# A change to a kernel

A Trainium2 kernel in raw Bass. Each change is traced through the code before it is run; then its result is given, and at the end why.

## The inputs

From the reference program:

~~~python
D_MODEL = 1024
BATCH = 1
SEQ = 512
DEPTH = 1
EPS = 1e-6
D_MIX = D_MODEL
RET_HEADS = 4
RET_DK = 128
RET_DV = 128
RET_WIDTH = RET_HEADS * RET_DV
RET_CHUNK = 128
RET_ROPE_THETA = 10000.0
DIFF_HEADS = 4
DIFF_DH = 64
DIFF_DV = 2 * DIFF_DH
DIFF_WIDTH = DIFF_HEADS * DIFF_DV
Q_BLOCK = 128
ROPE_THETA = 500000.0
ROT_DIM = DIFF_DH // 4
RET_Q = RET_HEADS * RET_DK
RET_K = RET_HEADS * RET_DK
RET_V = RET_HEADS * RET_DV
RET_G = RET_WIDTH
DIFF_Q = DIFF_HEADS * 2 * DIFF_DH
DIFF_K = DIFF_HEADS * 2 * DIFF_DH
DIFF_V = DIFF_HEADS * DIFF_DV
SPLITS = [RET_Q, RET_K, RET_V, RET_G, DIFF_Q, DIFF_K, DIFF_V]
D_IN_PROJ = sum(SPLITS)
N_EXPERTS = 32
TOP_K = 4
D_FF = D_MODEL
SWIGLU_LIMIT = 7.0
SWIGLU_ALPHA = 1.702
MOE_BLOCK = 128
kernel_name = "hybrid_retention_diffattn_moe_encoder"
~~~

The reference program's inputs, by name, type and shape:

~~~text
x: float32 [1, 512, 1024]
positions: int32 [1, 512]
norm1_w: float32 [1, 1024]
w_in: float32 [1, 1024, 3584]
ret_log_decay_fwd: float32 [1, 4]
ret_log_decay_bwd: float32 [1, 4]
ret_norm_w: float32 [1, 512]
q_norm_w: float32 [1, 64]
k_norm_w: float32 [1, 64]
lambda_q1: float32 [1, 64]
lambda_k1: float32 [1, 64]
lambda_q2: float32 [1, 64]
lambda_k2: float32 [1, 64]
diff_norm_w: float32 [1, 128]
w_out: float32 [1, 1024, 1024]
norm2_w: float32 [1, 1024]
w_router: float32 [1, 1024, 32]
b_router: float32 [1, 32]
w1: float32 [1, 32, 1024, 2048]
b1: float32 [1, 32, 2048]
w2: float32 [1, 32, 1024, 1024]
b2: float32 [1, 32, 1024]
~~~

## The kernel

This version passes the check below. Parts that the changes do not touch are left out, as marked.

~~~python
from contextlib import ExitStack
import concourse.bass as bass
from concourse import mybir
import numpy as np
P = 128
D = 1024
T = 512
NB = T // P
KD = D // P
HEADS = 4
DV = 128
DH = 64
ROT = DH // 4
NF8 = ROT // 2
NE = 32
TOPK = 4
W = 512
EPS = 1e-6
LIMIT = 7.0
ALPHA = 1.702
LAMBDA_INIT = 0.2
RING = 12
# ... lines 23 to 28 stand in the diff
ORDER = [0, 3, 5, 4, 1, 2]
FRONT_LOADS = [3, 3, 3, 0, 0, 0]
DIST = 896
PK = {}
_at = 0
for _n, _w in (("n1w", KD), ("n2w", KD), ("retw", HEADS), ("diffw", 1), ("invcol", 1), ("inv8", NF8), ("ldf", HEADS),
# ... lines 35 to 38 left out
GROUPS = [("Qd", 2048), ("Kd", 2560), ("Vd", 3072), ("Vr", 1024), ("G", 1536), ("Qr", 0), ("Kr", 512)]
TWO_PI = 2 * np.pi
C1 = 6.28125
C2 = float(np.float32(np.round((TWO_PI - C1) * 2**17) / 2**17))
# ... lines 43 to 49 stand in the diff
    ctx = ExitStack()
    with ctx:
        def sb(name, shape, dt=f32):
            return ctx.enter_context(nc.sbuf_tensor(name, shape, dt))
        def sem(name):
            return ctx.enter_context(nc.semaphore(name))
        ring = sb("ring", [P, RING, SLOT])
        X = sb("X", [P, NB, D])
# ... lines 58 to 61 left out
        ident = sb("ident", [P, P])
        before = sb("before", [P, P])
# ... lines 64 to 69 left out
        def tiny(*shape):
            n = int(np.prod(shape))
            a = small[:, small_used[0]:small_used[0] + n]
            small_used[0] += n
            if len(shape) == 2:
                a = a.rearrange("p (a b) -> p a b", a=shape[0])
            if len(shape) == 3:
                a = a.rearrange("p (a b c) -> p a b c", a=shape[0], b=shape[1])
            return a
        ssx, msx, rsx = tiny(2 * NB), tiny(2 * NB), tiny(2 * NB)
        ssq, msq, rsq = tiny(2, 32), tiny(2, 32), tiny(2, 32)
        negmax, rowsum, rowinv, lamc = tiny(32), tiny(32), tiny(32), tiny(16)
        sso, mso, rso = tiny(2, 16), tiny(2, 16), tiny(2, 16)
# ... lines 83 to 96 stand in the diff
            if len(split) == 2:
                return a.rearrange("p (a b) -> p a b", a=split[0])
            if len(split) == 3:
                return a.rearrange("p (a b c) -> p a b c", a=split[0], b=split[1])
            return a
# ... lines 102 to 126 left out
        qdT = slots(7, 1, HEADS)
        kdT = slots(8, 1, HEADS)
        vd = slots(9, 1, NB)
        mixT = slots(8, 2, KD)
        vr = slots(10, 1, NB)
# ... lines 132 to 150 stand in the diff
        ring_in = [sem(f"ring_in{s}") for s in range(RING)]
        consts, consts0 = sem("consts"), sem("consts0")
        dve, act_own = sem("dve_chain"), sem("act_chain")
        sq_x, ms_x, sd_x, rs_x, xs_ready, xT_done, hT_ready = (sem(n) for n in (
            "sq_x", "ms_x", "sd_x", "rs_x", "xs_ready", "xT_done", "hT_ready"))
        red_ready, trig_ready, dexp_in, dexp_ready, lam_in, lam_exp = (sem(n) for n in (
            "red_ready", "trig_ready", "dexp_in", "dexp_ready", "lam_in", "lam_exp"))
        proj_done, proj_evac, sq_used, ms_q, sd_q, qk_ready = (sem(n) for n in (
            "proj_done", "proj_evac", "sq_used", "ms_q", "sd_q", "qk_ready"))
        qkT_done, qkT_evac, rot_done, rope_done = (sem(n) for n in ("qkT_done", "qkT_evac", "rot_done", "rope_done"))
        sc_done, max_ready, exp_done, comb_done, aT_done, aT_evac, av_done, o_evac, o_sq = (sem(n) for n in (
            "sc_done", "max_ready", "exp_done", "comb_done", "aT_done", "aT_evac", "av_done", "o_evac", "o_sq"))
        ms_o, sd_o, o_ready, mixT_done, mixT_ready = (sem(n) for n in ("ms_o", "sd_o", "o_ready", "mixT_done", "mixT_ready"))
        sig_g, st_done, std_ready, yv_done, y_evac, y_sq = (sem(n) for n in (
            "sig_g", "st_done", "std_ready", "yv_done", "y_evac", "y_sq"))
        op_done, res_ready, h2_ready, h2T_done, h2T_ready, lg_done, lg_ready = (sem(n) for n in (
            "op_done", "res_ready", "h2_ready", "h2T_done", "h2T_ready", "lg_done", "lg_ready"))
# ... lines 168 to 181 stand in the diff
        def bank(b, a=0, n=W):
            return ps[:, b, a:a + n]
        def wide(b):
            return ps[:, b:b + 2, :]
        def spread(ap, n):
            return ap.unsqueeze(len(ap.shape)).to_broadcast(list(ap.shape) + [n])
# ... lines 188 to 194 left out
        def pair(s):
            return ring[:, s:s + 2, :].rearrange("p s (k n) -> p (s k) n", n=W)
        def over_count(eng):
            return eng.value_load(over_at[0:1, MAX_OVER:MAX_OVER + 1], min_val=0, max_val=MAX_OVER)
        def further(eng, one_pass):
            eng.wait_ge(over_ready, 1)
            n_over = over_count(eng)
            with eng.If(n_over > 0):
                with eng.Fori(0, n_over) as j:
                    at = eng.value_load(over_at[0:1, bass.ds(j, 1)], min_val=0, max_val=MAX_CHUNK * NE - 1)
                    e = eng.value_load(over_e[0:1, bass.ds(j, 1)], min_val=0, max_val=NE - 1)
                    one_pass(j + NE, e, at)
        block = ctx.enter_context(nc.Block())
        @block.sync
        def _(sp):
            for b in range(NB):
                sp.dma_start(X[:, b, :], x_v[b]).then_inc(x_in[b], 16)
            for g, (_, c) in enumerate(GROUPS):
                if g >= 3:
                    sp.wait_ge(proj_done, 4 * (g - 2))
                sp.dma_start(pair(2 * (g % 3)), w_in_v[:, :, c:c + W]).then_inc(ring_in[2 * (g % 3)], 16)
            for n in range(2):
                sp.wait_ge(proj_done, 4 * (5 + n))
                sp.dma_start(pair(2 + 2 * n), w_out_v[:, :, n * W:(n + 1) * W]).then_inc(ring_in[2 + 2 * n], 16)
            def load(e, c):
# ... lines 220 to 223 left out
                sp.dma_start(pair(2 * ORDER[c]), src.rearrange("a p k n -> p (a k) n")).then_inc(ring_in[2 * ORDER[c]], 16)
            for c in range(CHUNKS):
                s = ORDER[c]
                if c == 0:
                    sp.wait_ge(proj_done, 4 * 7)
                if s == 3:
                    sp.wait_ge(mixT_done, NB)
                    sp.wait_ge(sc_done, 2 * NB * HEADS)
                if s == 4:
                    sp.wait_ge(op_done, 2 * NB)
                if s == 5:
                    sp.wait_ge(yv_done, NB * HEADS)
                    sp.wait_ge(o_ready, 2)
                if s == 1:
                    sp.wait_ge(op_done, 2 * NB)
                load(0, c)
            def weights(n, e):
                for c in range(CHUNKS):
                    if c in (0, 2):
                        sp.wait_ge(chunk_used, 2 * n + (c // 2 - 1))
                    elif c < 4:
                        sp.wait_ge(up_done, 4 * n + (c - 3))
                    else:
                        sp.wait_ge(down_done, 2 * n + (c - 5))
                    load(e, c)
# ... lines 249 to 257 stand in the diff
        def _(pool):
            nc.gpsimd.memset(ident[:, :], 0.0).then_inc(consts0, 1)
            nc.gpsimd.memset(before[:, :], 1.0).then_inc(consts0, 1)
            nc.gpsimd.memset(swap[:, :], 0.0).then_inc(consts0, 1)
            nc.gpsimd.memset(ones[:, :], 1.0).then_inc(consts0, 1)
            pool.wait_ge(consts0, 4)
            nc.gpsimd.affine_select(out=ident[:, :], in_=ident[:, :], compare_op=ALU.not_equal, fill=1.0, base=0,
                                    pattern=[[-1, P]], channel_multiplier=1).then_inc(consts, 1)
            nc.gpsimd.affine_select(out=before[:, :], in_=before[:, :], compare_op=ALU.is_gt, fill=0.0, base=0,
                                    pattern=[[1, P]], channel_multiplier=-1).then_inc(consts, 1)
            nc.gpsimd.affine_select(out=swap[:, :], in_=swap[:, :], compare_op=ALU.not_equal, fill=-1.0, base=-DH,
                                    pattern=[[-1, P]], channel_multiplier=1).then_inc(consts0, 1)
            pool.wait_ge(consts0, 5)
            nc.gpsimd.affine_select(out=swap[:, :], in_=swap[:, :], compare_op=ALU.not_equal, fill=1.0, base=DH,
                                    pattern=[[-1, P]], channel_multiplier=1).then_inc(consts, 1)
            nc.gpsimd.iota(iota_s[:, :], pattern=[[1, P]], base=0, channel_multiplier=0,
# ... lines 274 to 281 stand in the diff
                pool.sem_inc(fetches, 1)
# ... lines 283 to 295 stand in the diff
            def link(ins):
                own[0] += 1
                ins.then_inc(act_own, 1)
                act.wait_ge(act_own, own[0])
            act.dma_start(par_sb[:, :], par).then_inc(par_in, 16)
            act.dma_start(pos_sb, pos).then_inc(pos_in, 16)
            act.dma_start(wr_sb[:, :, :], w_router.rearrange("a (k p) e -> p (a k) e", p=P)).then_inc(wr_in, 16)
            for b in range(NB):
                act.wait_ge(x_in[b], 16)
                nc.scalar.activation(sqs, X[:, b, :], ACT.Square, accum_out=ssx[:, b:b + 1]).then_inc(sq_x, 1)
# ... lines 306 to 311 left out
                nc.scalar.activation(xs[:, b % 2, :], X[:, b, :], ACT.Copy, scale=rsx[:, b:b + 1]).then_inc(xs_ready, 1)
# ... lines 313 to 315 left out
            nc.scalar.activation(cs_row[:, :, :], red[:, :, T:NANG], ACT.Sin).then_inc(trig_ready, 1)
# ... lines 317 to 320 left out
            def evac(j):
# ... lines 322 to 325 left out
                if name in ("Qd", "Kd"):
# ... lines 327 to 329 left out
                    nc.scalar.activation(sqs[:, (j % 2) * W:(j % 2 + 1) * W], src, ACT.Square).then_inc(proj_evac, 1)
                elif name in ("Qr", "Kr"):
# ... lines 332 to 334 left out
                    nc.scalar.activation(qsb[:, j % 2, :], src, ACT.Copy,
                                         scale=1.0 if name == "Qr" else P ** -0.5).then_inc(proj_evac, 1)
                else:
                    dst = {"Vd": vd, "Vr": vr, "G": gg}[name]
# ... lines 339 to 347 left out
            for g, dst in enumerate((qdT, kdT)):
                for i in range(NB):
                    act.wait_ge(qkT_done, 4 * g + i + 1)
                    nc.scalar.activation(dst[:, :, i * P:(i + 1) * P],
                                         bank(3 + i).rearrange("p (h t) -> p h t", h=HEADS), ACT.Copy,
                                         scale=DH ** -0.5 if g == 0 else 1.0).then_inc(qkT_evac, 1)
            def a_out(u):
# ... lines 355 to 357 left out
                nc.scalar.activation(aT[:, u % 2, :], bank(7), ACT.Copy).then_inc(aT_evac, 1)
            def o_out(i):
                act.wait_ge(av_done, HEADS * (i + 1))
# ... lines 361 to 363 left out
                nc.scalar.activation(sqs[:, 0:W], bank(2), ACT.Square).then_inc(o_evac, 1)
# ... lines 365 to 383 left out
            for i in range(NB):
                act.wait_ge(yv_done, NB * HEADS)
                if i == 0:
                    act.wait_ge(comb_done, NB * HEADS)
                nc.scalar.activation(yrow[:, i, :], bank(2 + i), ACT.Copy)
                if i >= 2:
                    act.wait_ge(y_sq, i - 1)
                nc.scalar.activation(sqs[:, (i % 2) * W:(i % 2 + 1) * W], bank(2 + i), ACT.Square).then_inc(y_evac, 1)
# ... lines 392 to 398 stand in the diff
                act.wait_ge(sq_x, NB + b + 1)
                act.wait_ge(ms_x, NB + b + 1)
                nc.scalar.activation(msx[:, NB + b:NB + b + 1], msx[:, NB + b:NB + b + 1], ACT.Sqrt).then_inc(sd_x, 1)
                act.wait_ge(rs_x, NB + b + 1)
                nc.scalar.activation(h2[:, b, :], X[:, b, :], ACT.Copy, scale=rsx[:, NB + b:NB + b + 1]).then_inc(h2_ready, 1)
            for b in range(NB):
                act.wait_ge(h2_ready, b + 1)
                act.dma_start(h2_v[b], h2[:, b, :]).then_inc(h2_stored, 16)
            act.wait_ge(ev_in, 1)
            nc.scalar.activation(ev, ev, ACT.Exp).then_inc(ev_ready, 1)
# ... lines 409 to 441 stand in the diff
            own = [0]
            def link(ins):
                own[0] += 1
                ins.then_inc(dve, 1)
                v.wait_ge(dve, own[0])
            TS, TT, STT = nc.vector.tensor_scalar, nc.vector.tensor_tensor, nc.vector.scalar_tensor_tensor
            def norm_x(b, k):
                v.wait_ge(sq_x, k + 1)
                TS(msx[:, k:k + 1], ssx[:, k:k + 1], 1.0 / D, EPS, ALU.mult, ALU.add).then_inc(ms_x, 1)
                v.wait_ge(sd_x, k + 1)
                nc.vector.reciprocal(rsx[:, k:k + 1], msx[:, k:k + 1]).then_inc(rs_x, 1)
            def norm_T(b):
# ... lines 454 to 456 left out
                TT(hT[:, :, b * P:(b + 1) * P], wide(2 * b).rearrange("p s (k t) -> p (s k) t", t=P),
                   spread(pcols("n1w"), P), ALU.mult).then_inc(hT_ready, 1)
# ... lines 459 to 464 left out
            v.wait_ge(consts, 5)
# ... lines 466 to 470 left out
            for s, shift in enumerate((0.0, 0.25)):
# ... lines 472 to 479 left out
                ins = TS(r, r, PI_LOW, -PI_LOW, ALU.min, ALU.max)
                if s:
                    ins.then_inc(red_ready, 1)
                else:
                    link(ins)
            for h in range(HEADS):
                link(TS(dtmp, dist, 0.0, pcols("ldb")[:, h:h + 1], ALU.min, ALU.mult))
                link(TS(decay[:, h, :], dist, 0.0, pcols("ldf")[:, h:h + 1], ALU.max, ALU.mult))
                ins = TT(decay[:, h, :], decay[:, h, :], dtmp, ALU.subtract)
# ... lines 489 to 509 left out
            def qk_rest(g):
# ... lines 511 to 513 left out
                for i in range(NB):
                    cell = r[:, i, :].rearrange("p (a c) -> p a c", a=8)
# ... lines 516 to 545 left out
            def rope(r):
                q = r % 2
                dst = (qrT if r < 4 else krT)[:, r % 4, :]
# ... lines 549 to 598 left out
            for k, half in enumerate((1, 0)):
                for i in range(NB):
                    t = 4 * k + i
                    v.wait_ge(mixT_done, t + 1)
                    src = bank(6 + t % 2).rearrange("p (h t) -> p h t", h=HEADS)
                    dst = mixT[:, 4 * half:4 * half + 4, i * P:(i + 1) * P]
                    if half:
                        TS(dst, src, dw, None, ALU.mult).then_inc(mixT_ready, 1)
                    else:
                        TT(dst, src, spread(pcols("retw"), P), ALU.mult).then_inc(mixT_ready, 1)
            def h2_T(b):
# ... lines 610 to 612 left out
                TT(h2T[:, b % 2, :].rearrange("p (k t) -> p k t", k=KD),
                   wide(4 + 2 * (b % 2)).rearrange("p s (k t) -> p (s k) t", t=P),
                   spread(pcols("n2w"), P), ALU.mult).then_inc(h2T_ready, 1)
            def choose(b):
                v.wait_ge(lg_done, b + 1)
                TT(logits[:, b, :], bank(b, 0, NE), pcols("brt"), ALU.add).then_inc(lg_ready, 1)
# ... lines 619 to 621 left out
            for b in range(NB):
                for s in range(2):
                    w = 2 * b + s
                    v.wait_ge(op_done, w + 1)
                    cell = X[:, b, s * W:(s + 1) * W]
                    TT(cell, bank(w % 4), cell, ALU.add).then_inc(res_ready, 1)
# ... lines 628 to 634 left out
            nc.vector.tensor_copy(topf, idx8[:, :, :]).then_inc(ev_in, 1)
            v.wait_ge(ev_in, 1)
            iota_e = iota_s[:, 0:NE].unsqueeze(1).to_broadcast([P, NB, NE])
            for k in range(TOPK):
                at = topf[:, :, k:k + 1].to_broadcast([P, NB, NE])
                if k == 0:
# ... lines 641 to 666 stand in the diff
                ins = TS(posm[:, c, :, :], eq.rearrange("p b e -> p e b"), -1.0 - CAP * c, None, ALU.add)
                if c == MAX_CHUNK - 1:
                    ins.then_inc(pos_ready, 1)
# ... lines 670 to 687 stand in the diff
                if t >= 2 or not first:
                    v.wait_ge(act_ready, 4 * n + (t - 1))
                TT(ub[:, t % 2, :].rearrange("p (m t) -> p m t", t=CAP), ps[:, t, 0:4 * CAP].rearrange("p (m t) -> p m t", t=CAP),
                   spread(b1_sb[:, bass.ds(e, 1), 4 * t:4 * t + 4].rearrange("p a m -> p (a m)"), CAP), ALU.add
                   ).then_inc(ub_ready, 1)
                glu, lin = ub[:, t % 2, 0:2 * CAP], ub[:, t % 2, 2 * CAP:4 * CAP]
                v.wait_ge(ub_ready, 4 * n + (t + 1))
                TS(glu, glu, LIMIT, None, ALU.min).then_inc(glu_ready, 1)
                TS(lin, lin, LIMIT, -LIMIT, ALU.min, ALU.max).then_inc(lin_ready, 1)
                v.wait_ge(lin_ready, 4 * n + (t + 1))
                STT(lin, lin, 1.0, glu, ALU.add, ALU.mult).then_inc(gl_ready, 1)
                v.wait_ge(gl_ready, 4 * n + (t + 1))
# ... lines 700 to 751 stand in the diff
                link(TS(key, iota_s[:, 0:NE], 1.0 + NE * c, None, ALU.add))
                link(STT(key, bank(1, NB * NE, NE), float(CAP * c), key, ALU.is_gt, ALU.mult))
            keys = over_key.rearrange("p c e -> p (c e)")
# ... lines 755 to 759 left out
            link(TS(over_some, over_top, 0.0, None, ALU.is_gt))
            link(nc.vector.reduce_sum(over_n, over_some, AX.X))
            link(nc.vector.tensor_copy(over_at[:, MAX_OVER:MAX_OVER + 1], over_n))
# ... lines 763 to 789 stand in the diff
            pe.wait_ge(consts, 5)
            for b in range(NB):
                pe.wait_ge(xs_ready, b + 1)
                for k in range(KD):
                    t = TR(bank(2 * b + k // 4, (k % 4) * P, P), xs[:, b % 2, k * P:(k + 1) * P], ident[:, :])
# ... lines 795 to 813 left out
            def rotate(r):
                pe.wait_ge(proj_evac, 20 + r + 1)
                MM(bank(r % 2), swap[:, :], qsb[:, r % 2, :], start=True, stop=True).then_inc(rot_done, 1)
# ... lines 817 to 943 left out
            for b in range(NB):
                for c in range(b + 1):
                    m = MM(bank(1, b * NE, NE), (before if c == b else ones)[:, :], mask[:, c, :],
                           start=c == 0, stop=c == b)
# ... lines 948 to 968 stand in the diff
            def up(n, q, r):
                t, j = divmod(r, 4)
                c = 2 * (t // 2) + j // 2
                if r % 8 == 0:
                    weights(n, c)
                    if r == 0:
                        pe.wait_ge(htE_ready, n + 1)
                if r % 8 == 2:
                    weights(n, c)
                col = (2 * (t % 2) + j % 2) * P
                for k in range(KD):
                    m = MM(bank(t, j * CAP, CAP), pair(2 * ORDER[c])[:, k, col:col + P],
                           htE[:, q, k * CAP:(k + 1) * CAP], start=k == 0, stop=k == KD - 1)
                if j == 3:
# ... lines 983 to 1061 stand in the diff
           w_out, norm2_w, w_router, b_router, w1, b1, w2, b2):
    import concourse.bacc as bacc
    from concourse.bass_utils import run_bass_kernel_spmd as run
    def rows(a):
        return np.broadcast_to(np.asarray(a).reshape(1, -1), (P, np.asarray(a).size))
# ... lines 1067 to 1069 left out
    par = np.concatenate([
        np.asarray(norm1_w).reshape(KD, P).T, np.asarray(norm2_w).reshape(KD, P).T,
        np.asarray(ret_norm_w).reshape(HEADS, P).T, np.asarray(diff_norm_w).reshape(1, P).T,
        np.concatenate([inv_ret, inv_ret]).reshape(P, 1), rows(inv_diff),
        rows(ret_log_decay_fwd), rows(ret_log_decay_bwd), rows(q_norm_w), rows(k_norm_w),
# ... lines 1075 to 1082 stand in the diff
    aps = {n: nc.dram_tensor(f"in_{n}", a.shape, mybir.dt.from_np(a.dtype), kind="ExternalInput").ap()
# ... lines 1084 to 1089 stand in the diff
~~~

## The check

Each version is built for the chip and then run in the instruction-level simulator with its race detector on. The run must end, and the outputs must be finite and agree with the reference within bounds. A version can fail by a data race, a semaphore race, a deadlock, NaN or inf, wrong values, a read of memory that it has not written, or a refusal by the build. The simulator fills memory that was never written with NaN and refuses most reads of bytes that still belong to an earlier tile.

## Change 1, to the kernel above

~~~diff
--- before.py
+++ after.py
@@ -23,6 +23,7 @@
 SLOT = 2048
 CAP = 96
 MAX_CHUNK = -(-T // CAP)
+ASSIGNED = T * TOPK
 MAX_OVER = 24
 CHUNKS = 6
 W1_COLS = [0, D, W, D + W]
@@ -43,7 +44,7 @@
 C3 = float(np.float32(TWO_PI - C1 - C2))
 MAGIC = 1.5 * 2.0**23
 PI_LOW = 3.1415925
-def build_layer(nc, x, w_in, w_out, w_router, w1, b1t, w2, b2t, par, pos, h2_rows, out):
+def build_layer(nc, x, w_in, w_out, w_router, w1, b1t, w2, b2, par, pos, h2_rows, y_rows, out):
     f32, i32, u32 = mybir.dt.float32, mybir.dt.int32, mybir.dt.uint32
     f32r = mybir.dt.float32r
     ALU, ACT, AX = mybir.AluOpType, mybir.ActivationFunctionType, mybir.AxisListType
@@ -83,14 +84,14 @@
         lamt, lam2, neglam, dw = tiny(2), tiny(2), tiny(1), tiny(1)
         top8, topf, ev, gate4, esum = tiny(NB, 8), tiny(NB, 8), tiny(NB, TOPK), tiny(NB, TOPK), tiny(NB)
         idx8 = sb("idx8", [P, NB, 8], u32)
-        gate_y = tiny(1)
-        gate_s = tiny(2)
+        token_row = tiny(NB)
+        place_id, vacant = tiny(1), tiny(1)
         over_top = tiny(MAX_OVER)
         over_n = tiny(1)
         over_some = tiny(MAX_OVER)
         over_at = sb("over_at", [P, MAX_OVER + 1], i32)
         over_e = sb("over_e", [P, MAX_OVER], i32)
-        place_idx = sb("place_idx", [P, 2], u32)
+        place_idx, place_row = sb("place_idx", [P, 2], u32), sb("place_row", [P, 2], u32)
         arena = sb("arena", [P, 15872])
         def cut(at, n, *split):
             a = arena[:, at:at + n]
@@ -132,19 +133,20 @@
         gg = slots(11, 1, NB)
         posm = cut(0, MAX_CHUNK * NE * NB, MAX_CHUNK, NE, NB)
         b1_sb = cut(768, NE * 16, NE, 16)
-        b2_sb = cut(1280, NE * KD, NE, KD)
-        idgate = cut(1536, NE * NB * 2, NE, NB, 2)
+        gatesT = arena[0:NE, 1280:1280 + T]
         logits, mask = cut(1792, NB * NE, NB, NE), cut(1920, NB * NE, NB, NE)
         eq, gts = cut(2048, NB * NE, NB, NE), cut(2176, NB * NE, NB, NE)
-        over_key = cut(2048, (MAX_CHUNK - 1) * NE, MAX_CHUNK - 1, NE)
+        over_key = cut(2304, (MAX_CHUNK - 1) * NE, MAX_CHUNK - 1, NE)
         ub, sg = cut(2304, 8 * CAP, 2, 4 * CAP), cut(3072, 4 * CAP, 2, 2 * CAP)
         actT = cut(3456, KD * CAP, KD, CAP)
-        ybT = cut(6144, KD * CAP, KD, CAP)
-        htE = cut(6912, 2 * KD * CAP, 2, KD * CAP)
-        onehot = cut(8448, NB * CAP, NB, CAP)
+        b2_sb = arena[0:NE, 6144:6144 + D]
+        htE = cut(7168, 2 * KD * CAP, 2, KD * CAP)
+        onehot = cut(8704, NB * CAP, NB, CAP)
+        tokens = cut(10112, NE * NB * 2, NE, NB, 2)
+        choice = cut(2304, NB * NE, NB, NE)
+        yrows = arena[0:CAP, 9088:9088 + D]
         hrow = HT[0:CAP, 0:2 * D].rearrange("p (q d) -> p q d", q=2)
-        cmat = sb("cmat", [CAP, 2, T], f32r)
-        yhi, ylo = sb("yhi", [CAP, D], f32r), sb("ylo", [CAP, D], f32r)
+        chosen = ring.rearrange("p s c -> p (s c)")[:, 0:NB * TOPK * D].rearrange("p (b k d) -> p b k d", b=NB, k=TOPK)
         ps = ctx.enter_context(nc.psum_tensor("ps", [P, 8, W], f32))
         x_in = [sem(f"x_in{b}") for b in range(NB)]
         par_in, pos_in, wr_in, b1_in, b2_in = sem("par_in"), sem("pos_in"), sem("wr_in"), sem("b1_in"), sem("b2_in")
@@ -168,14 +170,18 @@
         ev_in, ev_ready, mask_ready, rank_done, pos_ready, h2_stored = (sem(n) for n in (
             "ev_in", "ev_ready", "mask_ready", "rank_done", "pos_ready", "h2_stored"))
         over_ready = sem("over_ready")
-        b_in, gate_ready, fetches = sem("b_in"), sem("gate_ready"), sem("fetches")
+        b_in, fetches, tokens_ready = sem("b_in"), sem("fetches"), sem("tokens_ready")
+        y_stored = [sem(f"y_stored{q}") for q in range(2)]
+        gts_ready, gT_done, gT_ready, bias_done, bias_added = (sem(n) for n in (
+            "gts_ready", "gT_done", "gT_ready", "bias_done", "bias_added"))
+        all_stored, vacant_ready = sem("all_stored"), sem("vacant_ready")
+        chosen_in = [sem(f"chosen_in{b}") for b in range(NB)]
         row_in = [sem(f"row_in{q}") for q in range(2)]
         (hot_ready, idx_done, idx_ready, hrT_done, htE_ready, up_done, ub_ready, glu_ready, lin_ready, gl_ready,
-         sg_ready, act_ready, chunk_used, down_done, yb_ready, yT_done, yhi_ready, y_ready, ct_done, c_ready, cmb_done,
-         cmb_added, out_done) = (sem(n) for n in (
+         sg_ready, act_ready, chunk_used, down_done, y_ready, sum_ready, out_done) = (sem(n) for n in (
              "hot_ready", "idx_done", "idx_ready", "hrT_done", "htE_ready", "up_done", "ub_ready", "glu_ready",
-             "lin_ready", "gl_ready", "sg_ready", "act_ready", "chunk_used", "down_done", "yb_ready", "yT_done",
-             "yhi_ready", "y_ready", "ct_done", "c_ready", "cmb_done", "cmb_added", "out_done"))
+             "lin_ready", "gl_ready", "sg_ready", "act_ready", "chunk_used", "down_done", "y_ready", "sum_ready",
+             "out_done"))
         def pcols(name):
             a, b = PK[name]
             return par_sb[:, a:b]
@@ -249,9 +255,12 @@
             with sp.Fori(1, NE) as n:
                 weights(n, n)
             further(sp, lambda n, e, at: weights(n, e))
-            n_over = over_count(sp)
-            for b in range(NB):
-                sp.wait_ge(cmb_added, 8 * n_over + (8 * (NE - 1) + 2 * (b + 1)))
+            sp.wait_ge(all_stored, 1)
+            for b in range(NB):
+                sp.dma_start(chosen[:, b, :, :], y_rows[b * P * TOPK:(b + 1) * P * TOPK, :].rearrange(
+                    "(p k) d -> p k d", k=TOPK)).then_inc(chosen_in[b], 16)
+            for b in range(NB):
+                sp.wait_ge(sum_ready, TOPK * (b + 1))
                 sp.dma_start(out_v[b], X[:, b, :]).then_inc(out_done, 16)
             sp.wait_ge(out_done, 16 * NB)
         @block.gpsimd
@@ -274,8 +283,12 @@
                            allow_small_or_imprecise_dtypes=True).then_inc(consts, 1)
             nc.gpsimd.iota(dist, pattern=[[1, DIST]], base=-(T - P), channel_multiplier=-1,
                            allow_small_or_imprecise_dtypes=True).then_inc(consts, 1)
-            pool.wait_ge(yv_done, NB * HEADS)
-            nc.gpsimd.iota(idgate[:, :, :, 0], pattern=[[0, NE], [P, NB]], base=0, channel_multiplier=1,
+            nc.gpsimd.iota(place_id, pattern=[[0, 1]], base=0, channel_multiplier=1,
+                           allow_small_or_imprecise_dtypes=True).then_inc(consts, 1)
+            nc.gpsimd.iota(token_row, pattern=[[TOPK * P, NB]], base=-ASSIGNED, channel_multiplier=TOPK,
+                           allow_small_or_imprecise_dtypes=True).then_inc(consts, 1)
+            pool.wait_ge(mixT_done, 2 * NB)
+            nc.gpsimd.iota(tokens[:, :, :, 0], pattern=[[0, NE], [P, NB]], base=0, channel_multiplier=1,
                            allow_small_or_imprecise_dtypes=True).then_inc(consts, 1)
             def fetch(n, q):
                 pool.wait_ge(idx_ready, n + 1)
@@ -283,13 +296,29 @@
                 nc.gpsimd.indirect_dma_start(hrow[:, q, :], None, h2_rows,
                                              bass.IndirectOffsetOnAxis(ap=place_idx[0:CAP, q:q + 1], axis=0)
                                              ).then_inc(row_in[q], 16)
+            def put(n, q):
+                pool.wait_ge(y_ready, n + 1)
+                pool.sem_inc(fetches, 1)
+                nc.gpsimd.indirect_dma_start(y_rows, bass.IndirectOffsetOnAxis(ap=place_row[0:CAP, q:q + 1], axis=0),
+                                             yrows, None).then_inc(y_stored[q], 16)
             pool.wait_ge(h2_stored, 16 * NB)
             fetch(0, 0)
+            fetch(1, 1)
             with pool.Fori(0, NE // 2 - 1) as i:
-                fetch(2 * i + 1, 1)
+                put(2 * i, 0)
                 fetch(2 * i + 2, 0)
-            fetch(NE - 1, 1)
-            further(pool, lambda n, e, at: fetch(n, 0))
+                put(2 * i + 1, 1)
+                fetch(2 * i + 3, 1)
+            put(NE - 2, 0)
+            put(NE - 1, 1)
+            def over_pass(n, e, at):
+                fetch(n, 0)
+                put(n, 0)
+            further(pool, over_pass)
+            n_over = over_count(pool)
+            pool.wait_ge(y_stored[0], 16 * n_over + 8 * NE)
+            pool.wait_ge(y_stored[1], 8 * NE)
+            pool.sem_inc(all_stored, 1)
         @block.scalar
         def _(act):
             own = [0]
@@ -392,7 +421,7 @@
             act.wait_ge(ms_o, 2)
             nc.scalar.activation(mso[:, 1, :], mso[:, 1, :], ACT.Sqrt).then_inc(sd_o, 1)
             act.dma_start(b1_sb, b1t.rearrange("p (e n) -> p e n", e=NE)).then_inc(b_in, 16)
-            act.dma_start(b2_sb, b2t.rearrange("p (e n) -> p e n", e=NE)).then_inc(b_in, 16)
+            act.dma_start(b2_sb, b2.rearrange("a e d -> (a e) d")).then_inc(b_in, 16)
             for b in range(NB):
                 act.wait_ge(res_ready, 2 * (b + 1))
                 nc.scalar.activation(sqs, X[:, b, :], ACT.Square, accum_out=ssx[:, NB + b:NB + b + 1]).then_inc(sq_x, 1)
@@ -409,33 +438,29 @@
             def gate_sigmoid(n, t):
                 act.wait_ge(glu_ready, 4 * n + (t + 1))
                 nc.scalar.activation(sg[:, t % 2, :], ub[:, t % 2, 0:2 * CAP], ACT.Sigmoid, scale=ALPHA).then_inc(sg_ready, 1)
-            def y_high(n):
-                act.wait_ge(yT_done, n + 1)
-                nc.scalar.activation(yhi[:, :], ps[0:CAP, 6:8, :], ACT.Copy, scale=gate_y[0:CAP, 0:1]
-                                     ).then_inc(yhi_ready, 1)
-            def c_out(n, q):
-                act.wait_ge(ct_done, n + 1)
-                nc.scalar.activation(cmat[:, q, :], ps[0:CAP, 7, :], ACT.Copy).then_inc(c_ready, 1)
-            def expert(n, q, first=False, last=False):
-                gate_sigmoid(n, 0)
-                if not first:
-                    y_high(n - 1)
-                for t in range(1, 4):
-                    gate_sigmoid(n, t)
-                if not last:
-                    c_out(n + 1, 1 - q)
-            c_out(0, 0)
-            expert(0, 0, first=True)
-            with act.Fori(0, NE // 2 - 1) as i:
-                expert(2 * i + 1, 1)
-                expert(2 * i + 2, 0)
-            expert(NE - 1, 1, last=True)
-            y_high(NE - 1)
-            def over_pass(n, e, at):
-                c_out(n, 0)
+            def y_out(n, q, before):
+                act.wait_ge(down_done, 2 * n + 2)
+                if before is not None:
+                    act.wait_ge(y_stored[1 - q], before)
+                nc.scalar.activation(yrows, ps[0:CAP, 4:6, :], ACT.Copy).then_inc(y_ready, 1)
+            def gate_sigmoids(n):
                 for t in range(4):
                     gate_sigmoid(n, t)
-                y_high(n)
+            def over_pass(n, e, at):
+                gate_sigmoids(n)
+                act.wait_ge(y_stored[1], 8 * NE)
+                y_out(n, 1, 16 * n - 8 * NE)
+            act.wait_ge(gT_done, 1)
+            nc.scalar.activation(gatesT, ps[0:NE, 2, :], ACT.Copy).then_inc(gT_ready, 1)
+            gate_sigmoids(0)
+            y_out(0, 0, None)
+            with act.Fori(0, NE // 2 - 1) as i:
+                gate_sigmoids(2 * i + 1)
+                y_out(2 * i + 1, 1, 16 * i + 16)
+                gate_sigmoids(2 * i + 2)
+                y_out(2 * i + 2, 0, 16 * i + 16)
+            gate_sigmoids(NE - 1)
+            y_out(NE - 1, 1, 8 * NE)
             further(act, over_pass)
         @block.vector
         def _(v):
@@ -641,26 +666,19 @@
                     link(TT(mask, iota_e, at, ALU.is_equal))
                 else:
                     link(TT(eq, iota_e, at, ALU.is_equal))
+                    if k == 1:
+                        link(nc.vector.tensor_copy(choice, eq))
+                    else:
+                        link(STT(choice, eq, float(k), choice, ALU.mult, ALU.add))
                     ins = TT(mask, mask, eq, ALU.add)
                     if k == TOPK - 1:
                         ins.then_inc(mask_ready, 1)
                     else:
                         link(ins)
-            v.wait_ge(ev_ready, 1)
-            link(nc.vector.reduce_sum(esum, ev, AX.X))
-            link(nc.vector.reciprocal(esum, esum))
-            link(TT(gate4, ev, spread(esum, TOPK), ALU.mult))
-            for k in range(TOPK):
-                at = topf[:, :, k:k + 1].to_broadcast([P, NB, NE])
-                link(TT(eq, iota_e, at, ALU.is_equal))
-                if k == 0:
-                    link(TT(gts, eq, gate4[:, :, k:k + 1].to_broadcast([P, NB, NE]), ALU.mult))
-                else:
-                    link(TT(eq, eq, gate4[:, :, k:k + 1].to_broadcast([P, NB, NE]), ALU.mult))
-                    link(TT(gts, gts, eq, ALU.add))
-            link(nc.vector.tensor_copy(idgate[:, :, :, 1], gts.rearrange("p b e -> p e b")))
+            v.wait_ge(consts, 8)
+            link(TT(tokens[:, :, :, 1], choice.rearrange("p b e -> p e b"), token_row.unsqueeze(1).to_broadcast([P, NE, NB]),
+                    ALU.add))
             v.wait_ge(rank_done, 1)
-            v.wait_ge(consts, 6)
             link(TS(eq, bank(1, 0, NB * NE).rearrange("p (b e) -> p b e", b=NB), 1.0, None, ALU.add))
             link(TT(eq, eq, mask, ALU.mult))
             for c in range(MAX_CHUNK):
@@ -670,18 +688,40 @@
                 else:
                     link(ins)
             v.wait_ge(pos_ready, 1)
+            v.wait_ge(ev_ready, 1)
+            link(nc.vector.reduce_sum(esum, ev, AX.X))
+            link(nc.vector.reciprocal(esum, esum))
+            link(TT(gate4, ev, spread(esum, TOPK), ALU.mult))
+            def chose(k, out):
+                link(TT(out, iota_e, topf[:, :, k:k + 1].to_broadcast([P, NB, NE]), ALU.is_equal))
+            def all_gates():
+                for k in range(TOPK):
+                    dst = eq if k else gts
+                    chose(k, dst)
+                    link(TT(dst, dst, gate4[:, :, k:k + 1].to_broadcast([P, NB, NE]), ALU.mult))
+                    if k:
+                        ins = TT(gts, gts, eq, ALU.add)
+                        if k == TOPK - 1:
+                            ins.then_inc(gts_ready, 1)
+                        else:
+                            link(ins)
             def hot(n, at):
                 TT(onehot, iota_s[:, 0:CAP].unsqueeze(1).to_broadcast([P, NB, CAP]),
                    spread(posm.rearrange("p c e b -> p (c e) b")[:, bass.ds(at, 1), :].rearrange("p a b -> p (a b)"), CAP), ALU.is_equal
                    ).then_inc(hot_ready, 1)
-            def places(n, q):
+            def places(n, q, stored=None):
                 v.wait_ge(idx_done, n + 1)
-                nc.vector.tensor_copy(place_idx[0:CAP, q:q + 1], ps[0:CAP, 5, 480:481])
-                nc.vector.tensor_copy(gate_s[0:CAP, q:q + 1], ps[0:CAP, 5, 481:482]).then_inc(idx_ready, 1)
+                if stored is not None:
+                    v.wait_ge(y_stored[q], stored)
+                nc.vector.tensor_copy(place_idx[0:CAP, q:q + 1], ps[0:CAP, 6, 0:1])
+                at = ps[0:CAP, 6, 1:2]
+                STT(vacant[0:CAP], at, 0.0, place_id[0:CAP], ALU.is_ge, ALU.mult).then_inc(vacant_ready, 1)
+                v.wait_ge(vacant_ready, n + 1)
+                STT(place_row[0:CAP, q:q + 1], at, float(ASSIGNED), vacant[0:CAP], ALU.add, ALU.add).then_inc(idx_ready, 1)
             def columns(n, q):
                 v.wait_ge(hrT_done, n + 1)
                 TT(htE[:, q, :].rearrange("p (k t) -> p k t", k=KD),
-                   ps[:, 4:6, 0:4 * CAP].rearrange("p s (k t) -> p s k t", t=CAP),
+                   ps[:, 6:8, CAP:5 * CAP].rearrange("p s (k t) -> p s k t", t=CAP),
                    spread(pcols("n2w").rearrange("p (s k) -> p s k", s=2), CAP), ALU.mult).then_inc(htE_ready, 1)
             def swiglu(n, e, t, first=False):
                 v.wait_ge(up_done, 4 * n + (t + 1))
@@ -700,52 +740,20 @@
                 v.wait_ge(sg_ready, 4 * n + (t + 1))
                 TT(actT[:, 2 * t:2 * t + 2, :], lin.rearrange("p (m t) -> p m t", t=CAP),
                    sg[:, t % 2, :].rearrange("p (m t) -> p m t", t=CAP), ALU.mult).then_inc(act_ready, 1)
-            def y_bias(n, e):
-                for s in range(2):
-                    v.wait_ge(down_done, 2 * n + (s + 1))
-                    TT(ybT[:, 4 * s:4 * s + 4, :], ps[:, 4 + s, 0:4 * CAP].rearrange("p (m t) -> p m t", t=CAP),
-                       spread(b2_sb[:, bass.ds(e, 1), 4 * s:4 * s + 4].rearrange("p a m -> p (a m)"), CAP), ALU.add
-                       ).then_inc(yb_ready, 1)
-            def y_gate(n, q):
-                nc.vector.tensor_copy(gate_y[0:CAP, 0:1], gate_s[0:CAP, q:q + 1]).then_inc(gate_ready, 1)
-            def y_low(n):
-                v.wait_ge(yhi_ready, n + 1)
-                STT(ylo[:, :].rearrange("p (s c) -> p s c", s=2), ps[0:CAP, 6:8, :], gate_y[0:CAP, 0:1],
-                    yhi[:, :].bitcast(f32).rearrange("p (s c) -> p s c", s=2), ALU.mult, ALU.subtract
-                    ).then_inc(y_ready, 1)
-            def add_sum(n, i):
-                v.wait_ge(cmb_done, 8 * n + (i + 1))
-                b, s = divmod(i, 2)
-                cell = X[:, b, s * W:(s + 1) * W]
-                TT(cell, bank(6 + i % 2), cell, ALU.add).then_inc(cmb_added, 1)
-            def expert(n, q, first=False, last=False):
+            def expert(n, q, stored=None, first=False, last=False):
                 if not last:
-                    v.wait_ge(ct_done, n + 1)
+                    v.wait_ge(idx_done, n + 1)
                     hot(n + 1, n + 1)
                 swiglu(n, n, 0, first)
                 if not last:
-                    places(n + 1, 1 - q)
-                if not first:
-                    y_low(n - 1)
-                swiglu(n, n, 1, first)
-                if not first:
-                    for i in range(3):
-                        add_sum(n - 1, i)
-                swiglu(n, n, 2, first)
-                if not first:
-                    for i in range(3, 6):
-                        add_sum(n - 1, i)
+                    places(n + 1, 1 - q, stored)
+                for t in range(1, 4):
+                    swiglu(n, n, t, first)
                 if not last:
                     columns(n + 1, 1 - q)
-                if not first:
-                    add_sum(n - 1, 6)
-                swiglu(n, n, 3, first)
-                if not first:
-                    add_sum(n - 1, 7)
-                y_gate(n, q)
-                y_bias(n, n)
             v.wait_ge(b_in, 32)
             hot(0, 0)
+            all_gates()
             places(0, 0)
             for c in range(1, MAX_CHUNK):
                 key = over_key[:, c - 1, :]
@@ -763,27 +771,29 @@
             link(TS(over_at[:, 0:MAX_OVER], over_top, -1.0, None, ALU.add))
             TS(over_e[:, :], over_at[:, 0:MAX_OVER], NE - 1, None, ALU.bitwise_and).then_inc(over_ready, 1)
             columns(0, 0)
+            for w in range(2 * NB):
+                v.wait_ge(bias_done, w + 1)
+                cell = X[:, w // 2, w % 2 * W:(w % 2 + 1) * W]
+                TT(cell, bank((6, 7, 2, 3)[w % 4]), cell, ALU.add).then_inc(bias_added, 1)
             expert(0, 0, first=True)
             with v.Fori(0, NE // 2 - 1) as i:
-                expert(2 * i + 1, 1)
-                expert(2 * i + 2, 0)
+                expert(2 * i + 1, 1, 16 * i + 16)
+                expert(2 * i + 2, 0, 16 * i + 16)
             expert(NE - 1, 1, last=True)
-            y_low(NE - 1)
-            for i in range(2 * NB):
-                add_sum(NE - 1, i)
             def over_pass(n, e, at):
-                v.wait_ge(ct_done, n)
+                v.wait_ge(idx_done, n)
                 hot(n, at)
-                places(n, 0)
+                places(n, 0, 16 * n - 8 * NE)
                 columns(n, 0)
                 for t in range(4):
                     swiglu(n, e, t)
-                y_gate(n, 0)
-                y_bias(n, e)
-                y_low(n)
-                for i in range(2 * NB):
-                    add_sum(n, i)
             further(v, over_pass)
+            for b in range(NB):
+                v.wait_ge(chosen_in[b], 16)
+                for k in range(TOPK):
+                    STT(X[:, b, :], chosen[:, b, k, :], gate4[:, b, k:k + 1], X[:, b, :], ALU.mult, ALU.add
+                        ).then_inc(sum_ready, 1)
+                    v.wait_ge(sum_ready, TOPK * b + k + 1)
         @block.tensor
         def _(pe):
             MM, TR = nc.tensor.matmul, nc.tensor.transpose
@@ -948,21 +958,17 @@
             for c in range(NB):
                 m = MM(bank(1, NB * NE, NE), ones[:, :], mask[:, c, :], start=c == 0, stop=c == NB - 1)
             m.then_inc(rank_done, 1)
-            def index(n, e, q):
+            def index(n, e):
                 pe.wait_ge(hot_ready, n + 1)
                 for b in range(NB):
-                    m = MM(ps[0:CAP, 5, 480:482], onehot[:, b, :],
-                           idgate[:, bass.ds(e, 1), b, :].rearrange("p a c -> p (a c)"), start=b == 0, stop=b == NB - 1)
+                    m = MM(ps[0:CAP, 6, 0:2], onehot[:, b, :],
+                           tokens[:, bass.ds(e, 1), b, :].rearrange("p a c -> p (a c)"), start=b == 0, stop=b == NB - 1)
                 m.then_inc(idx_done, 1)
             def turn_rows(n, q, k_th):
                 pe.wait_ge(row_in[q], k_th)
                 for k in range(KD):
-                    m = TR(bank(4 + k // 4, (k % 4) * CAP, CAP), hrow[:, q, k * P:(k + 1) * P], ident[0:CAP, 0:CAP])
+                    m = TR(bank(6 + k // 4, (k % 4 + 1) * CAP, CAP), hrow[:, q, k * P:(k + 1) * P], ident[0:CAP, 0:CAP])
                 m.then_inc(hrT_done, 1)
-            def turn_hot(n):
-                for b in range(NB):
-                    m = TR(ps[0:CAP, 7, b * P:(b + 1) * P], onehot[:, b, :], ident[:, :])
-                m.then_inc(ct_done, 1)
             def weights(n, c):
                 s = ORDER[c]
                 pe.wait_ge(ring_in[2 * s], 16 * n + 16 * (FRONT_LOADS[s] + 1))
@@ -983,79 +989,56 @@
                     m.then_inc(up_done, 1)
                 elif r % 8 == 5:
                     m.then_inc(chunk_used, 1)
-            def spread_sum(n, q, i):
-                b, s = divmod(i, 2)
-                if i == 0:
-                    pe.wait_ge(y_ready, n + 1)
-                    pe.wait_ge(c_ready, n + 1)
-                if i >= 2:
-                    pe.wait_ge(cmb_added, 8 * n + (i - 1))
-                for part in (yhi, ylo):
-                    m = MM(bank(6 + i % 2), cmat[:, q, b * P:(b + 1) * P], part[:, s * W:(s + 1) * W],
-                           start=part is yhi, stop=part is ylo)
-                m.then_inc(cmb_done, 1)
             def down(n):
                 for s in range(2):
                     weights(n, 4 + s)
-                    for j in range(4):
-                        for k in range(KD):
-                            if s == 0 and j == 0 and k % 2 == 0:
-                                pe.wait_ge(act_ready, 4 * n + (k // 2 + 1))
-                            m = MM(bank(4 + s, j * CAP, CAP), pair(2 * ORDER[4 + s])[:, k, j * P:(j + 1) * P],
-                                   actT[:, k, :], start=k == 0, stop=k == KD - 1)
+                    for k in range(KD):
+                        if s == 0 and k % 2 == 0:
+                            pe.wait_ge(act_ready, 4 * n + (k // 2 + 1))
+                        m = MM(ps[0:CAP, 4 + s, :], actT[:, k, :], pair(2 * ORDER[4 + s])[:, k, :],
+                               start=k == 0, stop=k == KD - 1)
                     m.then_inc(down_done, 1)
-            def turn_y(n):
-                pe.wait_ge(yb_ready, 2 * n + 2)
-                for k in range(KD):
-                    m = TR(ps[0:CAP, 6 + k // 4, (k % 4) * P:(k % 4 + 1) * P], ybT[:, k, :], ident[:, :])
-                m.then_inc(yT_done, 1)
             def expert(n, q, rows_next, first=False, last=False):
                 for r in range(4):
                     up(n, q, r)
                 if not last:
-                    index(n + 1, n + 1, 1 - q)
+                    index(n + 1, n + 1)
+                for r in range(4, 16):
+                    up(n, q, r)
+                if not last:
+                    turn_rows(n + 1, 1 - q, rows_next)
                 if not first:
-                    pe.wait_ge(c_ready, n + 1)
-                    turn_y(n - 1)
-                for r in range(4, 8):
-                    up(n, q, r)
-                for r in range(8, 16):
-                    up(n, q, r)
-                    if not first:
-                        spread_sum(n - 1, 1 - q, r - 8)
-                    if r == 13 and not last:
-                        turn_rows(n + 1, 1 - q, rows_next)
-                if not last:
-                    if not first:
-                        pe.wait_ge(cmb_added, 8 * n)
-                    turn_hot(n + 1)
-                    pe.wait_ge(htE_ready, n + 2)
+                    pe.wait_ge(y_ready, n)
                 down(n)
-            index(0, 0, 0)
+            def gate_biases():
+                for w in range(2 * NB):
+                    if w >= 4:
+                        pe.wait_ge(bias_added, w - 3)
+                    MM(bank((6, 7, 2, 3)[w % 4]), gatesT[:, w // 2 * P:(w // 2 + 1) * P], b2_sb[:, w % 2 * W:(w % 2 + 1) * W],
+                       start=True, stop=True).then_inc(bias_done, 1)
+            index(0, 0)
+            pe.wait_ge(gts_ready, 1)
+            for b in range(NB):
+                m = TR(ps[0:NE, 2, b * P:(b + 1) * P], gts[:, b, :], ident[:, :])
+            m.then_inc(gT_done, 1)
             turn_rows(0, 0, 16)
-            turn_hot(0)
-            pe.wait_ge(c_ready, 1)
+            pe.wait_ge(gT_ready, 1)
+            pe.wait_ge(b_in, 32)
+            pe.wait_ge(htE_ready, 1)
+            gate_biases()
+            pe.wait_ge(bias_added, 2 * NB)
             expert(0, 0, 16, first=True)
             with pe.Fori(0, NE // 2 - 1) as i:
                 expert(2 * i + 1, 1, 16 * i + 32)
                 expert(2 * i + 2, 0, 16 * i + 32)
             expert(NE - 1, 1, None, last=True)
-            pe.wait_ge(cmb_added, 8 * (NE - 1))
-            turn_y(NE - 1)
-            for i in range(2 * NB):
-                spread_sum(NE - 1, 1, i)
             def over_pass(n, e, at):
-                index(n, e, 0)
+                index(n, e)
                 turn_rows(n, 0, 16 * n + (16 - 16 * (NE // 2)))
-                pe.wait_ge(cmb_added, 8 * n)
-                turn_hot(n)
                 for r in range(16):
                     up(n, 0, r)
+                pe.wait_ge(y_ready, n)
                 down(n)
-                pe.wait_ge(c_ready, n + 1)
-                turn_y(n)
-                for i in range(2 * NB):
-                    spread_sum(n, 0, i)
             further(pe, over_pass)
 def kernel(x, positions, norm1_w, w_in, ret_log_decay_fwd, ret_log_decay_bwd, ret_norm_w,
            q_norm_w, k_norm_w, lambda_q1, lambda_k1, lambda_q2, lambda_k2, diff_norm_w,
@@ -1075,8 +1058,7 @@
         rows(lambda_q1), rows(lambda_k1), rows(lambda_q2), rows(lambda_k2), rows(b_router)], axis=1)
     pos = np.concatenate([rows(positions), np.asarray(positions).reshape(NB, P).T], axis=1)
     b1t = np.asarray(b1).reshape(NE, 2, 4, 2, P).transpose(4, 0, 2, 1, 3).reshape(P, NE * 16)
-    b2t = np.asarray(b2).reshape(NE, KD, P).transpose(2, 0, 1).reshape(P, NE * KD)
-    arrays = {"x": x, "w_in": w_in, "w_out": w_out, "w_router": w_router, "w1": w1, "w2": w2, "b1t": b1t, "b2t": b2t,
+    arrays = {"x": x, "w_in": w_in, "w_out": w_out, "w_router": w_router, "w1": w1, "w2": w2, "b1t": b1t, "b2": b2,
               "par": par, "pos": pos}
     arrays = {n: np.ascontiguousarray(a) for n, a in arrays.items()}
     nc = bacc.Bacc("TRN2", target_bir_lowering=False, num_devices=1, dynamic_dma_scratch_size=4096)
@@ -1084,6 +1066,7 @@
            for n, a in arrays.items()}
     out = nc.dram_tensor("out", (1, T, D), mybir.dt.float32, kind="ExternalOutput").ap()
     h2_rows = nc.dram_tensor("h2_rows", (T, D), mybir.dt.float32, kind="Internal").ap()
-    build_layer(nc, out=out, h2_rows=h2_rows, **aps)
+    y_rows = nc.dram_tensor("y_rows", (ASSIGNED + CAP, D), mybir.dt.float32, kind="Internal").ap()
+    build_layer(nc, out=out, h2_rows=h2_rows, y_rows=y_rows, **aps)
     r = run(nc, [{f"in_{n}": a for n, a in arrays.items()}], core_ids=[0])
     return r.results[0]["out"]
~~~

### Trace

1. The hunks, in order.
- Constants: `ASSIGNED` = 2048. `b2` replaces `b2t`, and `y_rows` is added.
- Tiles: `token_row`, `place_id`, `vacant`, `place_row` come in; `gate_y`, `gate_s`, `cmat`, `yhi`, `ylo` go.
- Arena: `gatesT` 1280, `choice`/`over_key` 2304, `b2_sb` 6144, `htE` 7168, `onehot` 8704, `yrows` 9088, `tokens` 10112. `chosen` views the ring.
- Semaphores: `y_stored[q]`, `all_stored`, `vacant_ready`, the gate and bias ones, `chosen_in`, `sum_ready`.
- SP: tail loads and output. Pool: three iotas, `fetch`/`put` order.
- ACT: `b2` load, `y_out` from banks 4-5.
- DVE: `choice`, gates, `places`, bias adds, final sums.
- PE: index in bank 6, rows turned in banks 6-7, `down` with tokens on partitions, bias matmuls.
- Host: `b2` and the DRAM tensor of 2144 rows.

2. Arena extents. `posm` is 6·32·4 = 768 columns; `b1_sb` 768-1280; `gatesT` 1280-1792; `logits` to `gts` 1792-2304; `ub` 2304-3072; `sg` 3072-3456; `actT` 3456-4224; `b2_sb` 6144-7168; `htE` 7168-8704; `onehot` 8704-9088; `yrows` 9088-10112; `tokens` 10112-10368, below 15872. `choice` and `over_key` share 2304 with `ub`. `choice` is last read by the linked `tokens[:, :, :, 1]` add, before the key loop, and the linked key chain ends before `swiglu`. `over_key` no longer covers `gts`, which PE still reads.

3. Does the early `b2_sb` DMA, or `tokens`, land on live attention data? Those earlier arena tiles are in left-out lines 102-126, so this cannot be decided. The `tokens` iota waits for `mixT_done` 8; the `b2` DMA sits after ACT's `ms_o` wait. Nothing printed puts a live tile at either address.

4. Row numbers. `token_row` = 512b + 4p - 2048, and `choice` becomes k (copy for k=1, then 2 and 3 added). An occupied slot sums to 4·token + k - 2048, at most -1. Adding 2048 gives rows 0..2047. An empty slot sums to 0, so `is_ge` gives `place_id` and row 2048+p, at most 2143. All 96 rows of one scatter are distinct, which the Trainium skill's DMA page demands of an indirect scatter. `place_idx` for an empty slot is 0, a written row. The STTs each have one PSUM input, which is legal.

5. `consts`: ident, before, swap, iota_s, dist make 5; `place_id` and `token_row` make 7; `tokens` 8. The old wait for 5 can see 7, but all increments come from Pool's one FIFO queue, so 5 still means the first five. DVE waits for 8 before reading `token_row`; `place_id` is covered too.

6. `put`/`places` counts. `expert(2i+1,1,16i+16)` calls `places(2i+2,0)`, needing `put(2i,0)`, the (i+1)th on q0: 16, 128 (i=7), 240 (i=14). The even half waits the same on q1 for `put(2i+1)`. Overflow n=32 waits 256, n=33 waits 272: 16 and 17 puts on q0. All match. `place_idx` is rewritten only after that put, which follows the fetch that read it.

7. `yrows` reuse. `y_out(2i+1,1,16i+16)` waits for `y_stored[0]` of `put(2i)`; `y_out(2i+2,0,...)` for `put(2i+1)`; `y_out(31,1,256)` for put(30). Overflow adds `y_stored[1]` 256 and `y_stored[0]` 16n-256. So each put has landed before the next starts, and no two share a count in flight. The repeated vacant DRAM rows are ordered too.

8. Deadlock? Pool does fetch 0, 1, then put 0, fetch 2, put 1, fetch 3. Fetch 1 needs `places(1)` after `swiglu(0,0)`, which needs only `up_done` 1 and the sigmoid. PE then passes `turn_rows(1,1,16)` and runs `down(0)`; ACT runs `y_out(0)`; put 0 lets `places(2)` pass at 16. In the middle, `places(n+1)` needs put(n-1), whose `y_out(n-1)` stands ahead of `gate_sigmoids(n)` on ACT. `row_in` targets: 32 at i=0, 256 at i=14, 272 at n=32; each equals its fetch count. After the loop puts 30 and 31 remain, both issued. No cycle.

9. Banks 6 and 7. `index(n+1)` writes bank 6 after `up` waited `htE_ready` n+1, so `columns(n)` is finished. `turn_rows(n+1)` writes after `row_in`, hence after `idx_ready`, whose STT follows the other bank 6 reads in DVE's FIFO. Columns 96-480 are disjoint from 0:2 and no sum stays open.

10. Banks 4, 5 and 0-3. `down(n)` overwrites 4-5 after `pe.wait_ge(y_ready, n)`, so `y_out(n-1)` has read. The removed `yT`/`cmb` waits guarded removed work. `up(n+1)` over banks 0-3 follows `down(n)`, which has waited `act_ready` 4n+4, past every `ub` read. `actT` is rewritten after an `up_done` that stands behind `down(n)` in PE order.

11. `down` maths: `actT[:, k, :]` is [128,96] stationary and the weight rows are [128,512] moving, giving [96,512], one bank, one group. s=0 and s=1 make columns 0-511 and 512-1023. ACT's copy of the two banks keeps the old shape.

12. Biases. `gts` is transposed to bank 2, copied to `gatesT` [32,512], and `gT_ready` precedes bank 2's reuse. Eight matmuls use 6,7,2,3 and w≥4 waits `bias_added` w-3. PE waits `b_in` 32, `htE_ready` 1, and `bias_added` 8 before `expert(0)`. That also keeps `up` off bank 1 while DVE reads counts for the overflow keys.

13. `eq` is overwritten by `chose` only after the `pos_ready` wait, and `gate4` lives on in its own tile until the last sums. `onehot` is rewritten after `idx_done`; its second reader `turn_hot` is gone.

14. Ending. `all_stored` follows both `y_stored` totals (256+16·n_over and 256). `chosen` is 16384 of the ring's 24576 columns. Every put follows `down`, hence every ring read and load is finished. Rows 4t+k are read as (p k). Each STT on X waits `sum_ready` before the next, and SP waits 4(b+1). Bias adds precede through PE's wait and later `up_done`.

15. Space: the removed tiles outweigh `place_row`. `small` grows three columns; its size is not printed.

16. No failure follows from the printed lines. The riskiest access is the `yrows`/`place_row` reuse around the scatter, closed by `act.wait_ge(y_stored[1 - q], before)` and the wait in `places`. The remaining doubt is the hidden arena tenants under `b2_sb` and `tokens`. A pass is forecast.

Verdict before the run: it passes the check (chance of passing: 69 in 100).

### Result

The version passed the check.

## Why change 1 passed

A near version deadlocked:

~~~text
DeadlockException: Deadlock detected!
simulate(): machine quiescent with 9 timeline(s) still parked — deadlock:
  The program has branches, so an instruction said to be still to come may never run.
  Core 0: DVE is stuck at I-2132 (TensorScalarPtr, kernel.py:794): chosen_in0 (Sem194) is 16 and must be >= 64. Everything found on this core that adds to it has run; SP I-227 (DMACopy, kernel.py:260) is the last in program order.
  Core 0: SP is stuck at I-232 (DMACopy, kernel.py:264): sum_ready (Sem215) is 0 and must be >= 4. DVE I-2132 (TensorScalarPtr, kernel.py:794) would add 1, but DVE is stuck at it; 15 more instructions would add to it.
[cut]
~~~

From that version to this one:

~~~diff
--- before.py
+++ after.py
@@ -790,5 +790,5 @@
             further(v, over_pass)
             for b in range(NB):
-                v.wait_ge(chosen_in[b], 16 * TOPK)
+                v.wait_ge(chosen_in[b], 16)
                 for k in range(TOPK):
                     STT(X[:, b, :], chosen[:, b, k, :], gate4[:, b, k:k + 1], X[:, b, :], ALU.mult, ALU.add
~~~

The hand-over at the end could most easily have broken. SP loads each block's expert rows, four to a token, with one DMA, `sp.dma_start(chosen[:, b, :, :], ...).then_inc(chosen_in[b], 16)`, and every `chosen_in[b]` is a semaphore of its own that nothing else increments. So its final value is 16, and `v.wait_ge(chosen_in[b], 16)` is met exactly when that load has landed. The Trainium skill's DMA page says the full 16 means all the data has landed. TOPK counts the rows per token inside the one transfer, not transfers.

The near version multiplies the wait by TOPK, making 64. Its message fits: DVE I-2132 sees 16 and must see 64, everything that adds has run, and SP I-232 sees `sum_ready` 0 and must see 4, which only the blocked sums could raise. The rule that a wait must not exceed its increments comes from code and message.

The other risk, scatter reuse, is closed by `act.wait_ge(y_stored[1 - q], before)` and, in `places`, `v.wait_ge(y_stored[q], stored)`. The DRAM rows are read only after `sp.wait_ge(all_stored, 1)`, raised behind both totals, 256 + 16·n_over and 256. The simulator pass settles nothing about the chip (not run).

The trace in hindsight. The forecast was right. Steps 6 to 8 decided it: put and reuse counts recount as 16, 128, 240, then 256 and 272 in overflow. Step 14 followed the ending from `all_stored` to `sum_ready` but never counted `chosen_in`: one DMA, 16, against a wait of 16. That is the line in which the near version differs, so the trace's reasons were incomplete there. Step 3 rested on left-out arena lines and step 15 on an unprinted size of `small`; the pass settles both for this build and simulator run.

To carry over. When several gathered rows come back through one DMA, compare the consumer's wait with the number of DMAs that increment that semaphore, 16 each, not with the number of rows they carry.
